# A change to a kernel

A Trainium2 kernel in raw Bass. Each change is traced through the code before it is run; then its result is given, and at the end why.

## The inputs

From the reference program:

~~~python
D_MODEL = 1024
BATCH = 1
SEQ = 2048
DEPTH = 1
EPS = 1e-6
HEAD_DIM = 64
GLA_HEADS = 4
GLA_DK = 48
GLA_DV = 96
GLA_WIDTH = GLA_HEADS * GLA_DV
GLA_GATE_RANK = 16
GLA_GATE_TEMP = 16.0
GLA_CHUNK = 64
LRU_WIDTH = 256
LRU_BLOCKS = 8
LRU_BLOCK = LRU_WIDTH // LRU_BLOCKS
LRU_C = 8.0
LRU_CONV = 4
SWA_HEADS = 6
SWA_WIDTH = SWA_HEADS * HEAD_DIM
DILATED_PATTERNS = ((128, 1), (512, 4), (2048, 16))
SWA_BLOCK = 128
ROPE_THETA = 500000.0
ROPE_DIM = HEAD_DIM // 4
MIX_WIDTH = GLA_WIDTH + LRU_WIDTH + SWA_WIDTH
FFN_DIM = 2816
FFN_CONV = 3
IN_SPLITS = (GLA_HEADS * GLA_DK, GLA_HEADS * GLA_DK, GLA_WIDTH, GLA_WIDTH, GLA_GATE_RANK,
             LRU_WIDTH, LRU_WIDTH, SWA_WIDTH, SWA_WIDTH, SWA_WIDTH)
IN_COLS = sum(IN_SPLITS)
kernel_name = 'hymba_style_gla_rglru_dilated_swa_trunk'
_drawn_inputs = setup_inputs
def setup_inputs(seed: int = 0) -> dict:
    key = jax.random.key(seed)
    ks = jax.random.split(key, 22)
    a0 = jax.random.uniform(ks[12], (DEPTH, LRU_WIDTH), jnp.float32, minval=0.9, maxval=0.999)
    a_base = a0 ** (1.0 / LRU_C)
    lru_lambda = jnp.log(a_base) - jnp.log1p(-a_base)
    return {
        'x': jax.random.normal(ks[0], (BATCH, SEQ, D_MODEL), jnp.float32),
        'norm_mix': _gain(ks[1], (DEPTH, D_MODEL)),
        'w_in': _normal(ks[2], (DEPTH, D_MODEL, IN_COLS), D_MODEL ** -0.5),
        'gla_w_gate': _normal(ks[3], (DEPTH, GLA_GATE_RANK, GLA_HEADS * GLA_DK), GLA_GATE_RANK ** -0.5),
        'gla_b_gate': _normal(ks[4], (DEPTH, GLA_HEADS * GLA_DK), 0.1),
        'gla_norm': _gain(ks[5], (DEPTH, GLA_DV)),
        'lru_conv_w': _normal(ks[6], (DEPTH, LRU_CONV, LRU_WIDTH), LRU_CONV ** -0.5),
        'lru_conv_b': _normal(ks[7], (DEPTH, LRU_WIDTH), 0.02),
        'lru_w_a': _normal(ks[8], (DEPTH, LRU_BLOCKS, LRU_BLOCK, LRU_BLOCK), LRU_BLOCK ** -0.5),
        'lru_b_a': _normal(ks[9], (DEPTH, LRU_WIDTH), 0.1),
        'lru_w_x': _normal(ks[10], (DEPTH, LRU_BLOCKS, LRU_BLOCK, LRU_BLOCK), LRU_BLOCK ** -0.5),
        'lru_b_x': _normal(ks[11], (DEPTH, LRU_WIDTH), 0.1),
        'lru_lambda': lru_lambda,
        'lru_norm': _gain(ks[13], (DEPTH, LRU_WIDTH)),
        'swa_norm': _gain(ks[14], (DEPTH, SWA_WIDTH)),
        'w_out': _normal(ks[15], (DEPTH, MIX_WIDTH, D_MODEL), MIX_WIDTH ** -0.5),
        'norm_ffn': _gain(ks[16], (DEPTH, D_MODEL)),
        'ffn_w_up': _normal(ks[17], (DEPTH, D_MODEL, 2 * FFN_DIM), D_MODEL ** -0.5),
        'ffn_conv_w': _normal(ks[18], (DEPTH, FFN_CONV, 2 * FFN_DIM), FFN_CONV ** -0.5),
        'ffn_conv_b': _normal(ks[19], (DEPTH, 2 * FFN_DIM), 0.02),
        'ffn_w_down': _normal(ks[20], (DEPTH, FFN_DIM, D_MODEL), FFN_DIM ** -0.5),
        'norm_final': _gain(ks[21], (D_MODEL,)),
    }
def setup_inputs(seed=0):
    import zlib
    import numpy as np
    out = dict(_drawn_inputs(seed))
    spreads = {}
    factors = {'gla_b_gate': 4.209, 'lru_b_a': 5.98, 'lru_b_x': 4.622, 'ffn_conv_b': 4.633}
    for name, (base, spread) in spreads.items():
        noise = np.random.default_rng([zlib.crc32(name.encode()), seed]).standard_normal(out[name].shape)
        drawn = base * np.exp(spread * noise) if base else spread * noise
        out[name] = __import__('jax').numpy.asarray(drawn.astype(out[name].dtype))
    for name, factor in factors.items():
        out[name] = (out[name] * factor).astype(out[name].dtype)
    return out
~~~

## The kernel

This version passes the check below. Parts that the changes do not touch are left out, as marked.

~~~python
from contextlib import ExitStack
import numpy as np
import concourse.bass as bass
from concourse import mybir
F32 = mybir.dt.float32
F32R = mybir.dt.float32r
BF16 = mybir.dt.bfloat16
ALU = mybir.AluOpType
ACT = mybir.ActivationFunctionType
AX = mybir.AxisListType
P = 128
D = 1024
KT = D // P
S = 2048
NB = 512
BLOCKS = S // NB
EPS = 1e-6
T_BI, T_BG, T_AQ, T_AK, T_AV, T_AR, T_CQ, T_CK, T_CV = 0, 2, 4, 6, 8, 11, 14, 17, 20
TILES = 23
# ... lines 20 to 24 left out
CH = 128
CHUNKS = S // CH
# ... lines 27 to 34 left out
PROJECTS = TILES * BLOCKS
FIRST = 2 * BLOCKS
LR_AT = [12 + 7 * b for b in range(BLOCKS)]
GL_AT = [45 + 11 * c // 4 for c in range(CHUNKS)]
GL_TURN_AT = [min(max(GL_AT[c] + 5, 54 + c), PROJECTS - 2) for c in range(CHUNKS)]
FRONT_ORIGIN = 165888
STAGED_AT = FRONT_ORIGIN - 12288
# ... lines 42 to 47 stand in the diff
ROTATE = [i ^ 8 if i < 16 else i for i in range(32)]
def free_semaphores(nc, used):
    nc.clear_and_free_semaphores(used)
# ... lines 51 to 59 left out
    return last
def three_passes(pe, out, w_hi, w_lo, x_hi, x_lo, first, last, resumed=False):
    pe.matmul(out, w_hi, x_hi, start=first, stop=False, skip_group_check=resumed)
# ... lines 63 to 69 stand in the diff
        def sb(name, shape, dt=F32):
            return ctx.enter_context(nc.sbuf_tensor(name, shape, dt))
        def sem(name):
            used.append(nc.alloc_semaphore(name))
            return used[-1]
        x_hi = sb("ip_x_hi", [P, KT, S], F32R)
        x_lo = sb("ip_x_lo", [P, KT, S], F32R)
        w_hi = sb("ip_w_hi", [P, 2, KT, P], F32R)
        w_lo = sb("ip_w_lo", [P, 2, KT, P], F32R)
        w_raw = sb("ip_w_raw", [P, KT, P])
        staged = nc.alloc_sbuf_tensor_at("ip_staged", [P, 2, NB], F32, offset=STAGED_AT)
        sb("ip_staged_place", [P, 2, NB])
        rstd = sb("ip_rstd", [P, S])
        MAP = 62464
        sb("front_map", [P, MAP // 4])
        def placed(name, shape, offset, dt=F32):
            return nc.alloc_sbuf_tensor_at(name, shape, dt, offset=FRONT_ORIGIN + offset)
# ... lines 87 to 92 left out
        w_second = nc.alloc_sbuf_tensor_at("ip_w_second", [P, KT, P], F32, offset=STAGED_AT)
# ... lines 94 to 106 left out
        v_tok = placed("gl_v_tok", [P, AW], 22528)
        k_tok = placed("gl_k_tok", [P, GP, P], 24064)
        scores = placed("gl_scores", [P, GH, CH], 25088)
        state = placed("gl_state", [P, 2, GP, 2, DV], 27136)
        w_gate = placed("gl_w_gate", [P, GP, P], 31232)
        keep = placed("gl_keep", [P, 2, CH], 30208, mybir.dt.uint32)
        idf = placed("gl_idf", [P, P], 60192)
        b_gate = placed("gl_b_gate", [P, GP], 32544)
        gl_gain = placed("gl_gain", [P, 3], 32576)
        e_end = placed("gl_e_end", [P, 2, GP], 32608)
        ss = placed("gl_ss", [P, 4, GH], 32640)
        gl_rstd = placed("gl_rstd", [P, 4, GH], 32704)
        lr_x = placed("lr_x", [P, LT, LTAPS - 1 + NB], 32768)
# ... lines 120 to 130 left out
        o_all = placed("gl_o_all", [P, 4, AW], 32768)
        square = placed("gl_square", [P, AW], 38912)
        o_n = placed("gl_o_n", [P, AW], 40448)
# ... lines 134 to 140 stand in the diff
        x_loaded = [sem(f"ip_x_loaded{i}") for i in range(X_RING)]
        x_first_loaded = [sem(f"ip_x_first_loaded{i}") for i in range(3)]
        consts_ready = sem("ip_consts_ready")
# ... lines 144 to 150 left out
        w_loaded = sem("ip_w_loaded")
        w_second_loaded = sem("ip_w_second_loaded")
        w_hi_ready = sem("ip_w_hi_ready")
        w_ready = sem("ip_w_ready")
        product_done = sem("ip_product_done")
# ... lines 156 to 194 left out
        z_copied = sem("gl_z_copied")
# ... lines 196 to 207 left out
        tok_ready = sem("gl_tok_ready")
        scores_done = sem("gl_scores_done")
        scores_ready = sem("gl_scores_ready")
# ... lines 211 to 213 left out
        o_ready = sem("gl_o_ready")
# ... lines 215 to 226 left out
        def blk(b):
            return slice(b * NB, (b + 1) * NB)
# ... lines 229 to 242 left out
        def wait_landed(engine, n):
            engine.wait_ge(stored[n % 2], 16 * (n // 2 + 2))
# ... lines 245 to 247 left out
        def _(sp):
            for p in range(2):
                sp.sem_inc(stored[p], 16)
            def load_weights(t):
# ... lines 252 to 254 left out
                if t > 0:
                    sp.wait_ge(w_ready, 1 if t == 2 else t)
                sp.dma_start(w_raw[:, :, :], w_tiles[t]).then_inc(w_loaded, 16)
# ... lines 258 to 266 left out
            def store(n):
# ... lines 268 to 274 left out
                sp.dma_start(proj_t[t][:, blk(b)], staged[:, n % 2, :]).then_inc(stored[n % 2], 16)
# ... lines 276 to 287 left out
            def lr_load_x(b):
# ... lines 289 to 294 left out
                else:
                    sp.wait_ge(lr_zeroed, 1)
                    sp.dma_start(lr_x[:, :, LTAPS - 1:], proj_t[T_BI:T_BI + LT, :, blk(0)].rearrange("g p s -> p g s")).then_inc(lr_x_in, 16)
            def lr_load_gate(b):
# ... lines 299 to 301 left out
                sp.dma_start(gate[:, :, :], proj_t[T_BG:T_BG + LT, :, blk(b)].rearrange("g p s -> p g s")).then_inc(lr_gate_in, 16)
# ... lines 303 to 311 left out
            def gl_load_low(j):
# ... lines 313 to 316 left out
                sp.dma_start(low_rank[:, j % 2, :], proj_t[T_AQ, :, at]).then_inc(low_loaded[j % 2], 16)
            def gl_load_qkv(j):
# ... lines 319 to 323 left out
                for dst, t, tiles in ((q_in, T_AQ, GP), (k_in, T_AK, GP), (v_in, T_AV, 3)):
                    sp.dma_start(dst[:, j % 2, :, :], proj_t[t:t + tiles, :, at].rearrange("g p s -> p g s")).then_inc(qkv_loaded[j % 2], 16)
            def gl_load_r(j):
                at = slice(j * CH, (j + 1) * CH)
# ... lines 328 to 332 left out
                sp.dma_start(r_in[:, j % 2, :, :], proj_t[T_AR:T_AR + 3, :, at].rearrange("g p s -> p g s")).then_inc(r_loaded[j % 2], 16)
# ... lines 334 to 336 left out
            def load_first_of_attention():
                sp.wait_ge(roped, BLOCKS * (T_CV - T_CQ))
                sp.wait_ge(lr_stored, 16 * BLOCKS)
                wait_landed(sp, BLOCKS * (T_CV - 1))
                sp.dma_start(idb[:, :], ident_bf).then_inc(first_in, 16)
# ... lines 342 to 347 stand in the diff
            sp.wait_ge(x_first_loaded[1], 16)
            load_weights(1)
            sp.wait_ge(x_first_loaded[2], 16)
# ... lines 351 to 354 left out
            for n in range(PROJECTS):
                for j in range(CHUNKS):
# ... lines 357 to 360 left out
                if n % 4 == 2 and 6 <= n and n // 4 + 2 < TILES:
# ... lines 362 to 373 left out
                for j in range(CHUNKS):
                    if n == GL_TURN_AT[j] + 1:
                        gl_store(j)
                    if n == GL_TURN_AT[j]:
# ... lines 378 to 383 stand in the diff
                    store(n - 1)
                if not is_rope(n):
                    store(n)
            sp.wait_ge(lr_stored, 16 * BLOCKS)
            for p in range(2):
                sp.wait_ge(gl_stored[p], 16 * CHUNKS // 2)
        @block.gpsimd
        def _(pool):
# ... lines 392 to 402 left out
            def square_outputs(j):
                pool.wait_ge(o_ready, j + 1)
# ... lines 405 to 418 left out
        def _(act):
            def weights_high(t, p, multiplied):
                if t == 1:
                    act.wait_ge(w_second_loaded, 16)
                else:
                    act.wait_ge(w_loaded, 16 * max(t, 1))
                if multiplied is not None:
                    act.wait_ge(product_done, multiplied)
# ... lines 427 to 493 left out
            def lr_std(b):
                act.wait_ge(lr_sums_done, b + 1)
                act.wait_ge(lr_h_ready, LT * (b + 1))
                act.activation(lr_rstd[:, :], banks[6][:, :], ACT.Sqrt, bias=eps[:, :], scale=1.0 / LW).then_inc(lr_std_ready, 1)
            def gl_gate(j):
# ... lines 499 to 505 left out
                ins.then_inc(z_copied, 1)
                act.wait_ge(z_copied, j + 1)
# ... lines 508 to 527 left out
            def gl_tokens(j):
# ... lines 529 to 533 left out
                act.activation(k_tok[:, :, :], k_bank[:, 0:GP * P].rearrange("p (m k) -> p m k", m=GP), ACT.Copy).then_inc(tok_ready, 1)
            def gl_output(j):
# ... lines 536 to 543 left out
                ins.then_inc(o_ready, 1)
# ... lines 545 to 570 left out
            for n in range(FIRST, PROJECTS + 1):
# ... lines 572 to 578 left out
                for j in range(CHUNKS):
                    if n == GL_AT[j] - 3:
                        gl_gate(j)
                if n % 4 == 0 and n // 4 + 1 < TILES:
# ... lines 583 to 596 left out
                        lr_std(b)
                for j in range(CHUNKS):
                    if n == GL_AT[j] - 3:
# ... lines 600 to 605 stand in the diff
            dve.memset(ones[:, :], 1.0).then_inc(consts_ready, 1)
            dve.memset(eps[:, :], EPS).then_inc(consts_ready, 1)
            def weights_low(t, p):
                dve.wait_ge(w_hi_ready, t + 1)
                dve.tensor_tensor(w_lo[:, p, :, :], raw_of(t)[:, :, :], w_hi[:, p, :, :].bitcast(F32),
                                  ALU.subtract).then_inc(w_ready, 1)
# ... lines 612 to 632 left out
            def drain(n):
                dve.wait_ge(product_done, n + 1)
                dve.wait_ge(stored[n % 2], 16 * (n // 2 + 1))
                at, bank, scale = staged[:, n % 2, :], banks[bank_of(n)][:, :], rstd[:, blk(place(n)[1])]
                if T_CQ <= place(n)[0] < T_CK:
                    dve.scalar_tensor_tensor(out=at, in0=bank, scalar=HD ** -0.5, in1=scale, op0=ALU.mult, op1=ALU.mult).then_inc(bank_free, 1)
                else:
                    dve.tensor_tensor(at, bank, scale, ALU.mult).then_inc(bank_free, 1)
# ... lines 641 to 750 left out
            def gl_mask(j):
# ... lines 752 to 759 left out
                ins.then_inc(scores_ready, 1)
# ... lines 761 to 773 left out
            def gl_sum_squares(j):
# ... lines 775 to 777 left out
                dve.tensor_reduce(ss[:, j % 4, :], square[:, :].rearrange("p (h v) -> p h v", v=DV), AX.X, ALU.add).then_inc(ss_ready, 1)
# ... lines 779 to 809 left out
            for n in range(FIRST, PROJECTS + 1):
# ... lines 811 to 828 left out
                if n % 4 == 1 and n // 4 + 1 < TILES and n >= 9:
# ... lines 830 to 843 left out
                if n < PROJECTS:
                    drain(n)
                if n in GL_AT:
# ... lines 847 to 852 stand in the diff
            def begin(n):
                t, b = place(n)
                if n < FIRST:
                    if b == 0:
                        pe.wait_ge(w_ready, t + 1)
# ... lines 858 to 860 left out
                else:
                    if b == 0:
                        pe.wait_ge(w_ready, t + 1)
# ... lines 864 to 868 left out
            def project(n, first, last):
                t, b = place(n)
                p = t % 2
                ins = product(pe, banks[bank_of(n)][:, :],
# ... lines 873 to 875 left out
                if last == KT:
                    ins.then_inc(product_done, 1)
            def sum_squares(b):
# ... lines 879 to 881 left out
                pe.matmul(banks[SUM_BANK[b]][:, :], ones[:, :], total[:, b % 2, :], start=True, stop=True).then_inc(sum_done, 1)
# ... lines 883 to 900 left out
            def gl_gate(j, turns):
# ... lines 902 to 905 left out
                else:
                    pe.wait_ge(z_copied, j)
                if turns:
                    pe.wait_ge(tok_ready, turns)
# ... lines 910 to 912 left out
            def gl_turn(j, gates):
                pe.wait_ge(factors_ready, j + 1)
                pe.wait_ge(z_copied, gates)
                if j:
                    pe.wait_ge(tok_ready, j)
# ... lines 918 to 922 left out
            def gl_inner(j):
                if j:
                    pe.wait_ge(o_ready, j)
# ... lines 926 to 935 left out
            def gl_update(j):
                pe.wait_ge(tok_ready, j + 1)
# ... lines 938 to 946 left out
            def gl_output(j, m):
                if m == 0:
                    pe.wait_ge(scores_ready, j + 1)
# ... lines 950 to 968 left out
            for n in range(PROJECTS):
# ... lines 970 to 991 left out
                    gl_turn(GL_AT.index(n), gates)
                    turns += 1
                    gl_inner(GL_AT.index(n))
# ... lines 995 to 1000 stand in the diff
SPAN = 128
TILES_0 = S // SPAN
DOUBLE = 8
FIRST_1 = TILES_0 + DOUBLE
TURNS = FIRST_1 + TILES_0
OW = HD + 1
ROW = HEADS * (OW + 1)
NEG = HEADS * OW
CW = HEADS * HD
# ... lines 1010 to 1012 left out
def attention_blocks():
# ... lines 1014 to 1017 left out
            yield 2, r, b
    for b in range(S // (DILATIONS[1] * SPAN)):
# ... lines 1020 to 1026 stand in the diff
        def sb(name, shape, dt=F32):
            return ctx.enter_context(nc.sbuf_tensor("at_" + name, shape, dt))
        def sem(name):
# ... lines 1030 to 1036 stand in the diff
        k_s = sb("k_s", [P, 2, GROUPS, 2 * SPAN])
# ... lines 1038 to 1044 stand in the diff
        inverse = sb("inverse", [P, HEADS, 1])
        o_f = sb("o_f", [P, 2, CW])
        squares = sb("squares", [P, CW])
        ss = sb("ss", [P, 2, 1])
        out = sb("out", [P, 2, GROUPS, NB])
        w_sums = sb("w_sums", [P, W_RING, 4, OC * P])
        masked = nc.alloc_sbuf_tensor_at("at_masked", [P, GROUPS, 2, 2 * SPAN], F32, offset=MASKED)
        def bank(name, n=1):
            return ctx.enter_context(nc.psum_tensor("at_" + name, [P, n * NB], F32))
        s_pair = [bank(f"s{i}", 2)[:, :].rearrange("p (h k) -> p h k", h=2) for i in range(2)]
# ... lines 1055 to 1073 stand in the diff
        pt_odd = sem("pt_odd")
        vt_done = sem("vt_done")
        v_ready = sem("v_ready")
# ... lines 1077 to 1087 left out
        stored = [sem(f"stored{i}") for i in range(4)]
# ... lines 1089 to 1100 left out
        def blk(b):
            return slice(b * NB, (b + 1) * NB)
# ... lines 1103 to 1164 left out
        def _(sp):
            def load_one(b, a, t, landed):
                sp.dma_start(qkv[:, a, :, blk(b)], proj_t[t:t + GROUPS, :, blk(b)].rearrange("g p s -> p g s")).then_inc(landed[b], 16)
            def store_sums(i):
# ... lines 1169 to 1173 left out
                sp.dma_start(rows_of(o_scratch[0 if i < TILES_0 else 1], i), place_of(i)).then_inc(stored[i % 4], 16)
            def store_values(b):
                sp.wait_ge(v_ready, b + 1)
                sp.dma_start(v_scratch[b * SPAN:(b + 1) * SPAN, :], v_tok[:, v_slot(b), :, :].rearrange("p h d -> p (h d)")).then_inc(v_stored, 16)
# ... lines 1178 to 1188 left out
            def load_rows(j):
                m = j - TILES_0
                if j < FIRST_1:
                    for p in range(4):
                        sp.wait_ge(stored[p], stores_below(TILES_0, p))
                else:
                    needed = TILES_0 + 2 * (blocks[j][1] + 1)
                    for p in range(4):
                        sp.wait_ge(stored[p], stores_below(needed, p))
                if m >= R_RING:
                    sp.wait_ge(joined, m - R_RING + 1)
                sp.dma_start(rows[:, m % R_RING, 0:parts(j), :], rows_of(o_scratch[0 if j < FIRST_1 else 1], j)).then_inc(rows_in[m % R_RING], 16)
# ... lines 1201 to 1206 stand in the diff
            def store_weights(i):
                sp.wait_ge(w_summed, 4 * (i + 1))
                sp.dma_start(s_t[i], w_sums[:, i % W_RING, :, :]).then_inc(w_stored[i % W_RING], 16)
            def load_first_of_projection():
                for i in range(W_RING):
                    sp.wait_ge(w_stored[i], 16 * len(range(i, KP, W_RING)))
                sp.dma_start(w_raw[:, 0, :, 0:P], w_slabs[0, :, :, 0:P]).then_inc(w_first_loaded, 16)
                for k in range(4):
                    sp.dma_start(mix_in[:, k, :], mix_t[k, :, blk(0)]).then_inc(mix_loaded[k], 16)
                sp.dma_start(w_raw[:, 0, :, P:2 * P], w_slabs[0, :, :, P:2 * P]).then_inc(w_loaded[0], 16)
                sp.dma_start(mix_fifth[:, :], mix_t[4, :, blk(0)]).then_inc(mix_loaded[4], 16)
                sp.dma_start(w_raw[:, 1, :, :], w_slabs[1]).then_inc(w_loaded[1], 16)
# ... lines 1219 to 1228 stand in the diff
                load_one(b, 1, T_CK, qk_in)
                if b:
                    load_one(b, 2, T_CV, values_in)
            for j in range(TURNS):
# ... lines 1233 to 1247 left out
                if TILES_0 <= j and j + 2 < TURNS:
# ... lines 1249 to 1259 left out
            for p in range(4):
                sp.wait_ge(stored[p], stores_below(FIRST_1, p))
        @block.gpsimd
        def _(pool):
            def stage(j):
                if j >= TILES_0 + 2:
                    pool.wait_ge(scores_ready, GROUPS * (j - 1))
# ... lines 1267 to 1269 left out
                if double(j):
                    for c in range(2):
                        pool.tensor_copy(k_s[:, j % 2, :, c * SPAN:(c + 1) * SPAN], tokens(1, j)[:, :, c, :]).then_inc(staged, 1)
                else:
                    pool.tensor_copy(k_s[:, j % 2, :, 0:SPAN], tokens_before(1, j)).then_inc(staged, 1)
                    pool.tensor_copy(k_s[:, j % 2, :, SPAN:2 * SPAN], tokens(1, j)).then_inc(staged, 1)
                    pool.tensor_copy(q_s[:, j % 2, :, 0:SPAN], tokens(0, j)).then_inc(staged, 1)
# ... lines 1277 to 1320 left out
        def _(act):
            def exps(j, g):
                act.wait_ge(max_ready, GROUPS * j + (g + 1))
                if j:
                    act.wait_ge(pt_done, GROUPS * j + (g - 2))
# ... lines 1326 to 1333 left out
            def turned_odd(i):
                act.wait_ge(pt_done, GROUPS * i + 2)
# ... lines 1336 to 1338 left out
            def take_values(b):
                act.wait_ge(vt_done, b + 1)
# ... lines 1341 to 1345 left out
                act.activation(v_tok[:, v_slot(b), :, 0:HD], v_bank[:, 0:CW].rearrange("p (h d) -> p h d", h=HEADS), ACT.Copy).then_inc(v_ready, 1)
            def stage_queries(j):
# ... lines 1348 to 1350 left out
                if j >= TILES_0 + 2:
                    act.wait_ge(scores_ready, GROUPS * (j - 1))
# ... lines 1353 to 1357 left out
            def norm(i):
# ... lines 1359 to 1363 left out
                act.wait_ge(squared, f + 1)
                act.activation(ss[:, i % 2, :], ss[:, i % 2, :], ACT.Ln, bias=eps[:, :], scale=1.0 / CW).then_inc(ln_ready, 1)
                act.wait_ge(ln_ready, f + 1)
# ... lines 1367 to 1373 stand in the diff
                    exps(j, 0)
                if j < FIRST_1:
                    exps(j, 1)
                if 0 <= j - 1 < TURNS:
                    turned_odd(j - 1)
                if FIRST_1 <= j < TURNS:
                    exps(j, 1)
                if j < TURNS:
                    exps(j, 2)
                if TILES_0 <= j - 1 < TURNS:
# ... lines 1384 to 1388 left out
                if j == TURNS + 1:
                    for k in range(4):
                        act.wait_ge(mix_loaded[k], 16)
                        act.activation(mix_even_hi[:, k, :], mix_in[:, k, :], ACT.Copy).then_inc(even_hi_ready, 1)
                if FIRST_1 <= j - 2 < TURNS:
                    norm(j - 2)
                if j == TURNS - 1:
                    act.wait_ge(w_first_loaded, 16)
                    act.activation(w_first[:, 0, :, :], w_raw[:, 0, :, 0:P], ACT.Copy).then_inc(first_hi_ready, 1)
        @block.vector
        def _(dve):
            dve.memset(eps[:, :], EPS).then_inc(cleared, 1)
            def maxima(j, g):
                dve.wait_ge(scores_ready, GROUPS * j + (g + 1))
# ... lines 1403 to 1407 left out
                if double(j):
                    dve.tensor_reduce(neg[:, j % 2, :, 2 * g:2 * g + 2].rearrange("p c h -> p h c"), at.rearrange("p h (c k) -> p h c k", c=2),
                                      AX.X, ALU.max, negate=True).then_inc(max_ready, 1)
                elif j < FIRST_1:
                    dve.tensor_reduce(neg[:, j % 2, 0, 2 * g:2 * g + 2], at[:, :, 0:width(j)], AX.X, ALU.max, negate=True).then_inc(max_ready, 1)
                else:
                    dve.wait_ge(probs_ready, GROUPS * (j - 1) + g + 1)
# ... lines 1415 to 1418 left out
                    ins.then_inc(max_ready, 1)
            def turned_even(i, g):
                dve.wait_ge(pt_done, GROUPS * i + (g + 1))
# ... lines 1422 to 1424 left out
            def find_low(i):
                m, n = i - TILES_0, parts(i)
                dve.wait_ge(rows_in[m % R_RING], 16 * (m // R_RING + 1))
                dve.wait_ge(max_ready, GROUPS * (i + 1))
                for p in (i % 2, i % 2 + 2):
                    dve.wait_ge(stored[p], stores_below(min(i, FIRST_1), p))
# ... lines 1431 to 1434 left out
            def take_sums(i):
                dve.wait_ge(o_done, i + 1)
                if i < TILES_0:
                    if i >= 4:
                        dve.wait_ge(stored[i % 4], 16 * (i // 4))
                    dve.tensor_copy(sums_at(i), o_pair[:, 0:1, 0:NEG]).then_inc(o_taken, 1)
                    dve.wait_ge(max_ready, GROUPS * (i + 1))
                    dve.tensor_copy(place_of(i)[:, 0, NEG:ROW], neg[:, i % 2, 0, :]).then_inc(neg_saved, 1)
                else:
# ... lines 1444 to 1446 left out
                    else:
                        for p in (i % 2, i % 2 + 2):
                            dve.wait_ge(stored[p], stores_below(min(i, FIRST_1), p))
                    dve.tensor_tensor(per_head(sums_at(i)), per_head(o_pair[:, 0:parts(i), 0:NEG]), weight_of(i, 0), ALU.mult).then_inc(o_taken, 1)
            def take_outputs(i):
# ... lines 1452 to 1456 left out
                if r == 0 and b >= 2:
                    dve.wait_ge(out_stored[b % 2], 16 * (b // 2))
                dve.tensor_tensor(out[:, b % 2, :, r::4], v_bank[:, 0:CW].rearrange("p (g i) -> p g i", g=GROUPS),
                                  gain[:, :].unsqueeze(2).to_broadcast([P, GROUPS, SPAN]), ALU.mult).then_inc(out_ready, 1)
            def normalise(i):
# ... lines 1462 to 1466 left out
                dve.reciprocal(inverse[:, :, :], total[:, :, HD:OW]).then_inc(inverted, 1)
# ... lines 1468 to 1470 left out
                dve.tensor_tensor(o_f[:, i % 2, :].rearrange("p (h d) -> p h d", d=HD), total[:, :, 0:HD],
                                  inverse[:, :, :].to_broadcast([P, HEADS, HD]), ALU.mult).then_inc(o_f_ready, 1)
            def first_low():
                dve.wait_ge(first_hi_ready, 1)
                dve.tensor_tensor(w_first[:, 1, :, :], w_raw[:, 0, :, 0:P], w_first[:, 0, :, :].bitcast(F32), ALU.subtract)
            def even_low(k):
                dve.wait_ge(even_hi_ready, k + 1)
                if k == 0:
# ... lines 1479 to 1485 stand in the diff
                if j < TURNS:
                    maxima(j, 1)
                if FIRST_1 <= j - 2 < TURNS:
                    normalise(j - 2)
                if 0 <= j - 1 < TURNS:
# ... lines 1491 to 1493 left out
                if j < TURNS:
                    maxima(j, 2)
                if TILES_0 <= j - 1 < TURNS:
                    find_low(j - 1)
                if j == TURNS:
                    first_low()
                    take_outputs(j - 3)
                if 0 <= j - 1 < TURNS:
                    take_sums(j - 1)
            take_outputs(TURNS - 2)
            normalise(TURNS - 1)
            for k in range(3):
                even_low(k)
            take_outputs(TURNS - 1)
# ... lines 1508 to 1523 stand in the diff
                if g == 0:
                    if pat == 0:
# ... lines 1526 to 1533 left out
                if GROUPS * j + g >= GROUPS * FIRST_1 + 2:
                    pe.wait_ge(max_ready, GROUPS * j + g - 1)
                elif GROUPS * j + g >= 2:
                    pe.wait_ge(probs_ready, GROUPS * j + g - 1)
                at = mask[:, 2 if double(j) else 1 if b else 0, :]
                to = scores_at(j, g)
                if j < FIRST_1:
                    for hh in range(2):
                        pe.matmul(to[:, hh, 0:width(j)], idb[:, :], at[:, 0:width(j)], start=True, stop=False)
                n = width(j) // parts(j)
                for c in range(parts(j)):
                    for hh in range(2):
                        heads = slice(HD * hh, HD * (hh + 1))
# ... lines 1547 to 1553 left out
                ins.then_inc(scores_ready, 1)
            def turn_probs(i, g):
                pe.wait_ge(probs_ready, GROUPS * i + (g + 1))
# ... lines 1557 to 1563 left out
            def sums(i, g):
# ... lines 1565 to 1574 left out
                for hh in range(2):
                    h = 2 * g + hh
                    for half in range(1 if first(i) else 2):
                        to = o_pair[:, half if double(i) else 0, h * OW:(h + 1) * OW]
                        at = slice((2 * hh + half) * SPAN, (2 * hh + half + 1) * SPAN)
                        ins = pe.matmul(to, probs_t[:, g, at], v_tok[:, v_half(i, half), h, :], start=half == 0 or double(i),
                                        stop=half == 1 or double(i) or first(i))
                if g == GROUPS - 1:
                    ins.then_inc(o_done, 1)
            def turn_outputs(i):
# ... lines 1585 to 1589 left out
                    pe.wait_ge(o_taken, FIRST_1)
                for g in range(GROUPS):
                    ins = pe.transpose(v_bank[:, g * SPAN:(g + 1) * SPAN], o_f[:, i % 2, g * SPAN:(g + 1) * SPAN], idf[:, :])
# ... lines 1593 to 1604 stand in the diff
                    turn_probs(j - 1, 2)
                if now:
# ... lines 1607 to 1613 stand in the diff
                if last:
                    sums(j - 1, 2)
def shape_constants():
    def bf16_bits(v):
        return (np.ascontiguousarray(v).view(np.uint32) >> 16).astype(np.uint16)
    rot = HD // 4
# ... lines 1620 to 1623 left out
    for head in range(2):
        lo = slice(head * HD, head * HD + rot // 2)
        hi = slice(head * HD + rot // 2, head * HD + rot)
        rope[lo, 0] = rope[hi, 0] = np.cos(angle)
        rope[lo, 1], rope[hi, 1] = -np.sin(angle), np.sin(angle)
    q = np.arange(SPAN)[:, None]
    k = np.arange(SPAN)[None, :]
    masks = np.full((P, 3, 2 * SPAN), -1e30, np.float32)
    masks[:, 0, :SPAN] = np.where(k <= q, 0.0, -1e30)
    masks[:, 1, :SPAN] = np.where(k >= q, 0.0, -1e30)
    masks[:, 1, SPAN:] = np.where(k <= q, 0.0, -1e30)
    masks[:, 2, :SPAN] = masks[:, 2, SPAN:] = np.where(k <= q, 0.0, -1e30)
    ident = np.eye(P, dtype=np.float32)
# ... lines 1637 to 1643 left out
HB = HALF // NB
# ... lines 1645 to 1653 left out
def output_projection(nc, block, used, mix_t, x_t, w_slabs, norm_gain, rstd, x2_t, h_t, origin, w_loaded, mix_loaded, out_stored,
                      w_raw, mix_in, w_first, mix_fifth, mix_even,
                      x2_stored, h_in, slab_in, slabs, h_raw, h_lo, h_hi, slab, slab_sums, slot, squares, total):
    with ExitStack() as ctx:
        def sb(name, shape, dt=F32):
            return ctx.enter_context(nc.sbuf_tensor("op_" + name, shape, dt))
        def sem(name):
            used.append(nc.alloc_semaphore("op_" + name))
            return used[-1]
        sb("map", [P, 217600 // 4])
        def placed(name, shape, offset, dt=F32):
            return nc.alloc_sbuf_tensor_at("op_" + name, shape, dt, offset=origin + offset)
# ... lines 1666 to 1676 left out
        banks = [ctx.enter_context(nc.psum_tensor(f"op_bank{i}", [P, NB], F32)) for i in range(4)]
# ... lines 1678 to 1682 left out
        w_ready = sem("w_ready")
# ... lines 1684 to 1686 left out
        product_done = sem("product_done")
# ... lines 1688 to 1701 left out
        def blk(b):
            return slice(b * NB, (b + 1) * NB)
        def mix_at(n):
            return mix_fifth[:, :] if n == 4 else mix_in[:, n % RING, :]
        def mix_known(engine, n):
            if n == 4:
                engine.wait_ge(mix_loaded[4], 16)
            else:
                engine.wait_ge(mix_loaded[n % RING], 16 * (n // RING + (0 if n % RING == 0 and n else 1)))
        @block.sync
        def _(sp):
            def load_weights(n):
                sp.wait_ge(w_ready, n - 1)
                sp.dma_start(w_raw[:, n % 2, :, :], w_slabs[n]).then_inc(w_loaded[n % 2], 16)
            def load_mix(b, ks=range(KT)):
                for k in ks:
                    n = KT * b + k
                    sp.wait_ge(mix_ready, n - RING + 1)
                    if k == 5:
                        sp.wait_ge(out_stored[b % 2], 16 * (b // 2 + 1))
                    sp.dma_start(mix_at(n), mix_t[k, :, blk(b)]).then_inc(mix_loaded[n % RING], 16)
            def load_x(b):
# ... lines 1724 to 1726 left out
                if b == 2:
                    sp.wait_ge(product_done, 2)
                    sp.wait_ge(mix_ready, 5)
                sp.dma_start(xs[b], x_t[:, :, blk(b)]).then_inc(x_loaded[b % 2], 16)
            def load_first_of_ffn():
                sp.wait_ge(product_done, KT * 3)
# ... lines 1733 to 1741 left out
            def load_first_slabs():
                sp.wait_ge(w_ready, OUT_SLABS)
# ... lines 1744 to 1776 left out
        def _(act):
            def second_high():
                act.wait_ge(w_loaded[0], 16)
                act.activation(w_hi[:, :, P:2 * P], w_raw[:, 0, :, P:], ACT.Copy).then_inc(second_hi_ready, 1)
            def weights_high(n):
                act.wait_ge(w_loaded[n % 2], 16 * (n // 2 + 1))
                to = slice(n * 2 * P, (n + 1) * 2 * P if n else P)
                act.activation(w_hi[:, :, to], w_raw[:, n % 2, :, :] if n else w_raw[:, 0, :, 0:P], ACT.Copy).then_inc(w_hi_ready, 1)
            def high(b, ks):
                if b >= 2 and ks[0] == 0:
                    act.wait_ge(product_done, KT * (b - 1))
# ... lines 1788 to 1978 left out
def conv_ffn(nc, block, used, op_product_done, op_added, op_first_low_ready, op_slab_summed, op_summed, op_square_ready, x2_t, h_t, slabs, w_down, conv, gains, rstd, a_t, s_t, t_t, out_t, origin, x2_stored, h_in, slab_in,
             b_raw, b_lo, b_hi_first, raw, s12, ring_first, op_squares, op_total):
    with ExitStack() as ctx:
        def sb(name, shape, dt=F32):
            return ctx.enter_context(nc.sbuf_tensor("ff_" + name, shape, dt))
        def sem(name):
            used.append(nc.alloc_semaphore("ff_" + name))
            return used[-1]
# ... lines 1987 to 1992 left out
        def placed(name, shape, offset, dt=F32):
            return nc.alloc_sbuf_tensor_at("ff_" + name, shape, dt, offset=origin + offset)
# ... lines 1995 to 2016 left out
        banks = [ctx.enter_context(nc.psum_tensor(f"ff_bank{i}", [P, NB], F32)) for i in range(8)]
        out_rstd = rstd[:, 0:HALF]
        total = rstd[:, HALF:S]
        consts_in = sem("consts_in")
# ... lines 2021 to 2034 left out
        product_done = sem("product_done")
# ... lines 2036 to 2064 left out
        out_stored = [sem(f"out_stored{b}") for b in range(HB)]
        X, Y, Z, SUM = (0, 5), (1, 6), (2, 7), (4, 3)
# ... lines 2067 to 2109 left out
        def blk(b):
            return slice(b * NB, (b + 1) * NB)
# ... lines 2112 to 2507 left out
        def _(dve):
# ... lines 2509 to 2596 left out
            def drain(half, d):
# ... lines 2598 to 2600 left out
                for i in range(OC):
# ... lines 2602 to 2607 left out
                    dve.tensor_tensor(at, banks[OC * DOWN[q][2] + i][:, :], at, ALU.add).then_inc(drained, 1)
# ... lines 2609 to 2675 left out
        def _(pe):
            def multiply(half, m):
# ... lines 2678 to 2680 left out
                o, bank, first = {"A00": (B00, X, True), "S1": (T1, Y, True), "S2": (T2, X, False), "A01": (B10, Z, True),
                                  "S3": (T3, X, False), "A11": (T4, X, False), "S4": (B11, Y, False)}[name]
                pe.wait_ge(w_lo_ready, M + 1)
                if half and g < 2 and first:
                    pe.wait_ge(drained, OC * (GROUPS_OF_DRAINS - 2) + bank[g] + 1)
# ... lines 2686 to 2706 left out
                ins.then_inc(product_done, 1)
# ... lines 2708 to 2726 left out
            def sum_squares(half, b):
                pe.wait_ge(drained, OC * GROUPS_OF_DRAINS * half + OC * (5 - b) + SUM[b] % OC + 1)
                pe.wait_ge(totalled, 4 * OC * half + OC * (4 - b))
                pe.matmul(banks[SUM[b]][:, :], ones[:, :], total[:, blk(b)], start=True, stop=True).then_inc(sum_done, 1)
            for half in range(HALVES):
                for m in range(USES):
# ... lines 2733 to 2737 left out
                    if half == 0 and m == 0:
# ... lines 2739 to 2743 left out
                        pe.matmul(banks[3][:, :], ones[:, :], op_squares[:, 1, :], start=False, stop=True).then_inc(op_sum_done, 1)
# ... lines 2745 to 2750 left out
            bank = banks[SUM[0]][:, :]
# ... lines 2752 to 2754 left out
            for i in range(OC):
                pe.wait_ge(square_ready, 7 * OC + i + 1)
                pe.matmul(bank, ones[:, :], squares[:, i % 2, :], start=False, stop=i == OC - 1).then_inc(tail_summed, 1)
# ... lines 2758 to 2761 left out
def program(nc, t, out_t):
    proj_t = nc.dram_tensor("proj_t", [TILES, P, S], F32, kind="Internal").ap()
# ... lines 2764 to 2772 left out
    def ffn_placed(name, shape, offset, dt=F32):
        return nc.alloc_sbuf_tensor_at("ff_" + name, shape, dt, offset=FFN_ORIGIN + offset)
# ... lines 2775 to 2779 left out
    def sem(name):
        across.append(nc.alloc_semaphore(name))
        return across[-1]
# ... lines 2783 to 2788 stand in the diff
    w_first_loaded = sem("op_w_first_loaded")
    mix_loaded = [sem(f"op_mix_loaded{i}") for i in range(5)]
    out_stored = [sem(f"at_out_stored{i}") for i in range(2)]
# ... lines 2792 to 2794 left out
    def placed(name, shape, offset, dt=F32):
        return nc.alloc_sbuf_tensor_at("op_" + name, shape, dt, offset=FFN_ORIGIN + offset)
    op_places = [placed("w_raw", [P, 2, KT, 2 * P], OP_W_RAW), placed("mix_in", [P, 4, NB], OP_MIX_IN),
                 placed("w_first", [P, 2, KT, P], 143872, F32R), placed("mix_fifth", [P, NB], 152064),
                 [placed(f"mix_even_{name}", [P, KT, NB], OP_MIX_EVEN + 16384 * i, F32R) for i, name in enumerate(("hi", "lo"))]]
    with ExitStack() as ctx:
# ... lines 2801 to 2809 stand in the diff
        rstd = ctx.enter_context(nc.sbuf_tensor("ffn_rstd", [P, S], F32))
        block = ctx.enter_context(nc.Block())
        taken_over = output_projection(nc, block, across, mix_t, t["x_t"], t["w_out"], t["gains"][:, 0, :], rstd, x2_t, h_t, FFN_ORIGIN, w_loaded, mix_loaded, out_stored,
# ... lines 2813 to 2819 left out
def kernel(**inputs):
# ... lines 2821 to 2827 left out
    sizes = (GH * DK, GH * DK, AW, AW, RANK, LW, LW, HEADS * HD, HEADS * HD, HEADS * HD)
# ... lines 2829 to 2864 left out
~~~

## The check

Each version is built for the chip and then run in the instruction-level simulator with its race detector on. The run must end, and the outputs must be finite and agree with the reference within bounds. A version can fail by a data race, a semaphore race, a deadlock, NaN or inf, wrong values, a read of memory that it has not written, or a refusal by the build. The simulator fills memory that was never written with NaN and refuses most reads of bytes that still belong to an earlier tile.

## Change 1, to the kernel above

~~~diff
--- before.py
+++ after.py
@@ -42,6 +42,8 @@
 X_RING = 3
 QK_FIRST = FRONT_ORIGIN + 45088
 ATTENTION_CONSTS = FRONT_ORIGIN + 61056
+NEG_AT = FRONT_ORIGIN + 60736
+V_FIRST_AT = 145408
 MASKED = 188416
 LARGEST = float(np.finfo(np.float32).max)
 HD = 64
@@ -63,7 +65,7 @@
     pe.matmul(out, w_hi, x_lo, start=False, stop=False, skip_group_check=resumed)
     return pe.matmul(out, w_lo, x_hi, start=False, stop=last, skip_group_check=resumed)
 def mixer_front(nc, x_t, norm_gain, w_tiles, rope, proj_t, gate_w, gate_b, causal, ident, gla_gain, lr_consts, lr_gate_w, mix_t,
-                stored, first_in, qk_first, idb, ident_bf, mask, masks):
+                stored, first_in, qk_first, idb, ident_bf, mask, masks, v_first, v_first_in, neg, first_scores_ready, first_max_ready):
     with ExitStack() as ctx:
         used = []
         ctx.callback(free_semaphores, nc, used)
@@ -134,7 +136,10 @@
         r_in = placed("gl_r_in", [P, 2, 3, CH], 41984)
         tables = placed("rp_tables", [P, 2, 2, NB], 45088)
         turned_pair = placed("rp_turned_pair", [P, 2, NB], 53280)
-        banks = [ctx.enter_context(nc.psum_tensor(f"ip_bank{i}", [P, NB], F32)) for i in range(8)]
+        pairs = [ctx.enter_context(nc.psum_tensor(f"ip_pair{i}", [P, 2 * NB], F32)) for i in range(2)]
+        singles = [ctx.enter_context(nc.psum_tensor(f"ip_bank{i}", [P, NB], F32)) for i in range(4)]
+        banks = singles[0:2] + [pairs[1][:, 0:NB], pairs[1][:, NB:], pairs[0][:, 0:NB], pairs[0][:, NB:]] + singles[2:4]
+        first_scores = [pair[:, :].rearrange("p (h k) -> p h k", h=2)[:, :, 0:SPAN] for pair in pairs]
         v_bank, k_bank, st_bank, turn_bank = banks[2], banks[3], banks[6], banks[7]
         s_bank = banks[4:6]
         gain_in = sem("ip_gain_in")
@@ -342,6 +347,11 @@
                 sp.dma_start(mask[:, :, :], masks).then_inc(first_in, 16)
                 for a, t in ((0, T_CQ), (1, T_CK)):
                     sp.dma_start(qk_first[:, a, :, :], proj_t[t:t + GROUPS, :, blk(0)].rearrange("g p s -> p g s")).then_inc(first_in, 16)
+            def load_first_values():
+                wait_landed(sp, BLOCKS * (T_CV + 2))
+                sp.wait_ge(product_done, BLOCKS * (TILES - 1))
+                sp.wait_ge(w_ready, TILES)
+                sp.dma_start(v_first[:, :, :], proj_t[T_CV:T_CV + GROUPS, :, blk(0)].rearrange("g p s -> p g s")).then_inc(v_first_in, 16)
             sp.dma_start(gain[:, :], norm_gain).then_inc(gain_in, 16)
             load_weights(0)
             load_x(0)
@@ -378,6 +388,8 @@
                         gl_load_r(j)
                 if n == BLOCKS * T_CV + 4:
                     load_first_of_attention()
+                if n == PROJECTS - 2:
+                    load_first_values()
                 if is_rope(n + 1):
                     load_tables(n + 1)
                 if is_rope(n - 1):
@@ -600,6 +612,7 @@
                         gl_exps(j)
                     if n == GL_AT[j] + 3:
                         gl_std(j)
+            act.preload_act_table_set("natural_log_exp_and_others")
         @block.vector
         def _(dve):
             dve.sem_inc(bank_free, 8)
@@ -847,6 +860,8 @@
                     gl_mask(GL_AT.index(n))
                 if is_rope(n):
                     turn_pairs(n)
+            dve.wait_ge(first_scores_ready, 1)
+            dve.tensor_reduce(neg[:, 0, 0, 0:2], first_scores[0], AX.X, ALU.max, negate=True).then_inc(first_max_ready, 1)
         @block.tensor
         def _(pe):
             pe.wait_ge(consts_ready, 2)
@@ -995,6 +1010,17 @@
                 if n + 4 in GL_AT:
                     gl_gate(GL_AT.index(n + 4), turns)
                     gates += 1
+            pe.wait_ge(first_in, 64)
+            pe.wait_ge(o_ready, CHUNKS)
+            pe.wait_ge(tok_ready, CHUNKS)
+            pe.wait_ge(z_copied, CHUNKS)
+            for g in range(2):
+                for hh in range(2):
+                    pe.matmul(first_scores[g][:, hh, :], idb[:, :], mask[:, 0, 0:SPAN], start=True, stop=False)
+                for hh in range(2):
+                    heads = slice(HD * hh, HD * (hh + 1))
+                    ins = pe.matmul(first_scores[g][:, hh, :], qk_first[heads, 0, g, 0:SPAN], qk_first[heads, 1, g, 0:SPAN], start=False, stop=True)
+                ins.then_inc(first_scores_ready, 1)
 HEADS = 6
 GROUPS = HEADS // 2
 DILATIONS = (1, 4, 16)
@@ -1020,7 +1046,7 @@
         for r in range(DILATIONS[1]):
             yield 1, r, b
 def dilated_attention(nc, proj_t, ident, swa_gain, v_scratch, o_scratch, mix_t, w_down, s_t,
-                      proj_stored, first_in, qk_first, idb, mask, w_slabs, w_loaded, w_first_loaded, mix_loaded, out_stored, w_raw, mix_in, w_first, mix_fifth, mix_even_hi, mix_even_lo):
+                      proj_stored, first_in, qk_first, idb, mask, v_first, v_first_in, neg, scores_ready, max_ready, w_slabs, w_loaded, w_first_loaded, mix_loaded, out_stored, w_raw, mix_in, w_first, mix_fifth, mix_even_hi, mix_even_lo):
     with ExitStack() as ctx:
         used = []
         ctx.callback(free_semaphores, nc, used)
@@ -1030,7 +1056,8 @@
             used.append(nc.alloc_semaphore("at_" + name))
             return used[-1]
         qkv = sb("qkv", [P, 3, GROUPS, S])
-        idf = sb("idf", [P, P])
+        idf = nc.alloc_sbuf_tensor_at("at_idf", [P, P], F32, offset=FRONT_ORIGIN + 60192)
+        sb("idf_place", [P, P])
         gain = sb("gain", [P, GROUPS])
         eps = sb("eps", [P, 1])
         q_s = sb("q_s", [P, 2, GROUPS, 2 * SPAN])
@@ -1038,7 +1065,7 @@
         v_tok = sb("v_tok", [P, V_RING, HEADS, OW])
         probs = sb("probs", [P, GROUPS, 4 * SPAN])
         probs_t = sb("probs_t", [P, GROUPS, 4 * SPAN])
-        neg = sb("neg", [P, 2, 2, HEADS])
+        sb("neg_place", [P, 2, 2, HEADS])
         o_sb = sb("o_sb", [P, 2, 2, ROW])
         rows = sb("rows", [P, R_RING, 2, ROW])
         weight = sb("weight", [P, 2, 2, 2, HEADS])
@@ -1055,19 +1082,16 @@
         t_bank = [bank(f"t{i}") for i in range(2)]
         o_pair = bank("o", 2)[:, :].rearrange("p (c k) -> p c k", c=2)
         o_bank, v_bank = o_pair[:, 0, :], o_pair[:, 1, :]
-        consts_in = sem("consts_in")
         gain_in = sem("gain_in")
         ones_set = sem("ones_set")
         w_in = [sem(f"w_in{i}") for i in range(W_RING)]
         w_summed = sem("w_summed")
         w_stored = [sem(f"w_stored{i}") for i in range(W_RING)]
         qk_in = [sem(f"qk_in{b}") for b in range(BLOCKS)]
-        values_in = [sem(f"values_in{b}") for b in range(BLOCKS)]
+        values_in = [v_first_in] + [sem(f"values_in{b}") for b in range(1, BLOCKS)]
         cleared = sem("cleared")
         q_staged = sem("q_staged")
         staged = sem("staged")
-        scores_ready = sem("scores_ready")
-        max_ready = sem("max_ready")
         probs_ready = sem("probs_ready")
         pt_done = sem("pt_done")
         pt_even = sem("pt_even")
@@ -1201,6 +1225,8 @@
             def load_weights(i):
                 if i >= W_RING:
                     sp.wait_ge(w_stored[i % W_RING], 16 * (i // W_RING))
+                if i == 0:
+                    sp.wait_ge(vt_done, 4)
                 for m in range(2):
                     sp.dma_start(w_sums[:, i % W_RING, 2 * m:2 * m + 2, :], w_down[m, 2 * i:2 * i + 2].rearrange("k p c -> p k c")
                                  ).then_inc(w_in[i % W_RING], 16)
@@ -1219,10 +1245,8 @@
             def store_out(b):
                 sp.wait_ge(out_ready, 4 * (b + 1))
                 sp.dma_start(mix_t[5:8, :, blk(b)].rearrange("g p s -> p g s"), out[:, b % 2, :, :]).then_inc(out_stored[b % 2], 16)
-            sp.dma_start(idf[:, :], ident).then_inc(consts_in, 16)
             for p in range(2):
                 sp.wait_ge(proj_stored[p], 16 + 16 * PROJECTS // 2)
-            load_one(0, 2, T_CV, values_in)
             sp.dma_start(gain[:, :], swa_gain).then_inc(gain_in, 16)
             for b in range(BLOCKS):
                 load_one(b, 0, T_CQ, qk_in)
@@ -1367,7 +1391,6 @@
                 act.activation(ss[:, i % 2, :], ss[:, i % 2, :], ACT.Exp, scale=-0.5).then_inc(rstd_ready, 1)
                 act.wait_ge(rstd_ready, f + 1)
                 act.activation(o_f[:, i % 2, :], o_f[:, i % 2, :], ACT.Copy, scale=ss[:, i % 2, :]).then_inc(scaled, 1)
-            act.preload_act_table_set("natural_log_exp_and_others")
             act.wait_ge(cleared, 1)
             for j in range(TURNS + 5):
                 if j < TURNS:
@@ -1479,7 +1502,7 @@
                     dve.wait_ge(probs_ready, GROUPS * TURNS)
                 dve.tensor_tensor(mix_even_lo[:, k, :], mix_in[:, k, :], mix_even_hi[:, k, :].bitcast(F32), ALU.subtract)
             for j in range(TURNS + 1):
-                if j < TURNS:
+                if 0 < j < TURNS:
                     maxima(j, 0)
                 if 0 <= j - 1 < TURNS:
                     turned_even(j - 1, 0)
@@ -1508,16 +1531,14 @@
             even_low(3)
         @block.tensor
         def _(pe):
-            pe.wait_ge(first_in, 64)
             def turn_values(b):
                 if b % 4 == 0:
                     pe.wait_ge(values_in[b // 4], 16)
-                if b == 0:
-                    pe.wait_ge(consts_in, 16)
                 if b:
                     pe.wait_ge(v_ready, b)
+                at = v_first if b < 4 else qkv[:, 2, :, :]
                 for g in range(GROUPS):
-                    ins = pe.transpose(v_bank[:, g * SPAN:(g + 1) * SPAN], qkv[:, 2, g, b * SPAN:(b + 1) * SPAN], idf[:, :])
+                    ins = pe.transpose(v_bank[:, g * SPAN:(g + 1) * SPAN], at[:, g, b * SPAN:(b + 1) * SPAN], idf[:, :])
                 ins.then_inc(vt_done, 1)
             def scores(j, g):
                 pat, r, b = blocks[j]
@@ -1593,12 +1614,14 @@
                 ins.then_inc(turned_out, 1)
             for j in range(TURNS + 4):
                 now, last = j < TURNS, 0 <= j - 1 < TURNS
-                if now:
+                if now and j:
                     scores(j, 0)
                 if last:
                     turn_probs(j - 1, 0)
-                if now:
+                if now and j:
                     scores(j, 1)
+                if j == 0:
+                    turn_values(j)
                 if last:
                     turn_probs(j - 1, 1)
                     sums(j - 1, 0)
@@ -1607,7 +1630,7 @@
                     scores(j, 2)
                 if last:
                     sums(j - 1, 1)
-                if j < TILES_0:
+                if 0 < j < TILES_0:
                     turn_values(j)
                 if FIRST_1 <= j - 3 < TURNS:
                     turn_outputs(j - 3)
@@ -2783,6 +2806,11 @@
     proj_stored = [sem(f"ip_stored{i}") for i in range(2)]
     first_in = sem("at_first_in")
     qk_first = nc.alloc_sbuf_tensor_at("at_qk_first", [P, 2, GROUPS, NB], F32, offset=QK_FIRST)
+    v_first = nc.alloc_sbuf_tensor_at("at_v_first", [P, GROUPS, NB], F32, offset=V_FIRST_AT)
+    v_first_in = sem("at_v_first_in")
+    neg = nc.alloc_sbuf_tensor_at("at_neg", [P, 2, 2, HEADS], F32, offset=NEG_AT)
+    scores_ready, max_ready = sem("at_scores_ready"), sem("at_max_ready")
+    handed_over = (v_first, v_first_in, neg, scores_ready, max_ready)
     idb = nc.alloc_sbuf_tensor_at("at_idb", [P, P], BF16, offset=ATTENTION_CONSTS)
     mask = nc.alloc_sbuf_tensor_at("at_mask", [P, 3, 2 * SPAN], BF16, offset=ATTENTION_CONSTS + 256)
     w_loaded = [sem(f"op_w_loaded{i}") for i in range(2)]
@@ -2801,9 +2829,9 @@
         ctx.enter_context(nc.sbuf_tensor("pad_to_1k", [P, 224], F32))
         mixer_front(nc, t["x_t"], t["norm_mix"], t["w_in"], t["rope"], proj_t, t["gla_w_gate"], t["gla_b_gate"], t["causal"], t["ident"],
                     t["gla_norm"], t["lru"], t["lru_w"], mix_t,
-                    proj_stored, first_in, qk_first, idb, t["ident_bf"].bitcast(BF16), mask, t["masks"].bitcast(BF16))
+                    proj_stored, first_in, qk_first, idb, t["ident_bf"].bitcast(BF16), mask, t["masks"].bitcast(BF16), *handed_over)
         dilated_attention(nc, proj_t, t["ident"], t["swa_norm"], v_scratch, o_scratch, mix_t, t["w_down"], s_t,
-                          proj_stored, first_in, qk_first, idb, mask,
+                          proj_stored, first_in, qk_first, idb, mask, *handed_over,
                           t["w_out"], w_loaded, w_first_loaded, mix_loaded, out_stored, *op_places[0:4], *op_places[4])
     with ExitStack() as ctx:
         ctx.callback(free_semaphores, nc, across)
~~~

### Trace

1. Hunks in order.
- Constants `NEG_AT` and `V_FIRST_AT`; new `mixer_front` parameters.
- PSUM: `pairs` and `singles` replace eight banks; `first_scores` is added.
- SP: `load_first_values` at n == PROJECTS-2 (n = 90).
- ACT: the table preload moves to the end of the front.
- DVE: one reduce at the end of the front, into `neg`.
- PE: four waits and the scores of turn 0, groups 0 and 1.
- Attention: `idf` becomes an alias at FRONT_ORIGIN+60192; `neg`, `scores_ready`, `max_ready` and `v_first_in` are handed in; `consts_in` is gone.
- `load_weights(0)` gains a wait on `vt_done` 4; the loads of ident and of values block 0 go; `maxima(0,0)`, `scores(0,0)` and `scores(0,1)` are skipped; `turn_values(0)` moves earlier; `turn_values(b<4)` reads `v_first`.
- `program`: allocations and calls.

2. Which bytes does `v_first` cover? It is 3·512·4 = 6144 bytes, 145408..151552. Working back from STAGED_AT = 153600: `w_raw` is 4096 bytes, 149504..153600; `w_lo` is 8192 bytes, 141312..149504, so slot 0 is 141312..145408 and slot 1 is 145408..149504. `v_first` covers all of `w_lo` slot 1 and the lower half of `w_raw`.

3. Are those bytes dead when the DMA is issued? Tile 21 (p = 1) is the last to use `w_lo[1]`, at n = 84..87. `sp.wait_ge(product_done, BLOCKS * (TILES - 1))` is 88, so product 87 is complete. Tile 22 has p = 0 and ends exactly at 145408. `w_raw` is last read for tile 22, by ACT and then by DVE; DVE waits `w_hi_ready` t+1 before its subtract, and `w_ready` reaches 23 only after that subtract. `sp.wait_ge(w_ready, TILES)` closes it.

4. Is the source landed? The DMA reads block 0 of tiles 20, 21 and 22, stored at n = 80, 84 and 88, all on `stored[0]`. `wait_landed(sp, 88)` asks for 16·(44+2) = 736. The initial 16 plus stores 0, 2, ..., 88 (45 of them) gives 16·46 = 736, and store 90 comes later in the same SP trip. The value can only be met with all 45 complete, so the Trainium skill's DMA-page warning about two DMAs sharing a semaphore does not bite.

5. Can SP block for ever at n = 90? `weights_low(22)` comes at n = 85 on DVE (85 % 4 = 1, 85//4+1 = 22). Product 87 needs only drains whose staged slots are freed by stores issued before this point; even the later drain(89) needs only `stored[1]` ≥ 720, which store 87 brings, and drain(90) needs 736, which store 88 brings. No cycle appears.

6. PSUM map. Allocation order gives pair0 = physical 0,1; pair1 = 2,3; singles = 4..7. So `banks[0:2]` are physical 4,5; `banks[2:4]` are 2,3; `banks[4:6]` are 0,1; `banks[6:8]` are 6,7. In attention `s_pair[0]` and `s_pair[1]` are allocated first, at 0,1 and 2,3. Both sides name the same banks. The views are [P, 512] slices indexed like tensors.

7. Are the front's readers of pair0 and pair1 finished? pair1 holds `v_bank` and `k_bank`, read by ACT up to `tok_ready`; `pe.wait_ge(tok_ready, CHUNKS)` covers them. pair0 is `s_bank`; its DVE reader increments `scores_ready`, which PE already waited for at 16 in `gl_output(15, 0)`. `o_ready` and `z_copied` at 16 cover the output and gate results wherever they sit. The definition of `bank_of` and the last output transposes are left out. Two `singles` remain for the projections, and `turn_bank` and `st_bank` are outside the pairs, so the printed lines show no conflict.

8. Operands of the early scores. `first_in` 64 is four DMAs: idb, mask and two of `qk_first`. Each hh has its own bank: mask matmul with start, then q·k with stop, so no start clears another group; the PSUM page's zero region is one bank. Heads are partitions 0..63 or 64..127 for both operands. Mask row 0, width 128, suits block 0 of pattern 0. The pair g = 0 reaches DVE after increment 1, while g = 1 writes physical 2,3: different banks from the 0,1 that DVE reads.

9. Counts afterwards. The front leaves `scores_ready` = 2 and `max_ready` = 1. Attention: `maxima(0,1)` waits 2; `scores(0,2)` waits `probs_ready` 1 and brings 3; `maxima(0,2)` waits 3; turn 1 group 0 waits 4. `exps(0,0)` waits `max_ready` 1. The skips match one for one (`if now and j`, `if 0 < j < TURNS`). Both semaphores live in `across`, so the front's clear does not touch them.

10. `neg`: 96 bytes at 226624..226720, between idf's end (226080+512 = 226592) and 226944. The reduce writes [P, 2] from [P, 2, 128], as the j = 0 branch of `maxima` did. Does a left-out constant of the front sit at 60736..60832 of the map? Those placements are not printed; the printed ones stay clear.

11. `idf` alias: the bytes are written in the front under `gl_idf`, with the same [P, P] F32 shape, for PE's transposes there. PE is the reader in attention and already waited for that load in the front. Does anything overwrite them? The attention bump buffers excluding v_tok, rows and w_sums end near 124.5 KB; `masked` ends at 194560 and `qk_first` at 223264. The `mix_even` offset is not printed; an overlap with the last `turn_outputs` cannot be shown.

12. `v_first` life in attention. PE waits `values_in[0]` = `v_first_in` ≥ 16. It is read for b = 0..3; b = 4 onward reads `qkv[:, 2]`, loaded for blocks 1..3 by `if b:`. Patterns 1 and 2 take values through `v_scratch`, and the printed `tokens` calls use a = 0,1, so unloaded `qkv[:, 2, :, 0:512]` has no printed reader. What overwrites `v_first`? At least `w_sums` slot 0, by the wait's design, and `sp.wait_ge(vt_done, 4)` orders that. The ring lengths are left out, so the exact start cannot be totalled.

13. Could that wait hang? `vt_done` 4 comes at PE j = 3. It needs `v_ready` 3 and turns 0..2. `take_sums(i)` needs a store only from i = 4, and all qkv loads precede SP's loop. A hang would need a value ring shorter than four; that constant is not printed.

14. `turn_values(0)` before `scores(0,2)`: it writes `v_bank` (physical 7), idle at j = 0, and still precedes `sums(0,·)`. The removed `first_in` and `consts_in` waits are covered by PE's front waits. ACT's preload follows the last `gl_std` at n = 89; Copy is in every table set, by the ScalarE page.

15. Weighing. The riskiest new access is the `v_first` DMA over `w_lo[1]` and `w_raw`; it closes on `product_done` 88 and `w_ready` 23. What remains open rests on unseen placements (`neg`, `idf`, the start of `w_sums`), and no printed line breaks them. The forecast is a pass; a data race would be next.

Verdict before the run: it passes the check (chance of passing: 80 in 100).

### Result

The version read memory that it had not written, or went out of bounds.

~~~text
RuntimeError: Attempt to read data for sbuf tensor at_idf_6648 (id: 86) accessed memory that's potentially conflicting with
  - gl_idf_95 (line 88, 
~~~

## Why change 1 failed

Another version passed the same check. Against the failing version (the hunks that bear on the fault; 2 others are left out):

~~~diff
--- before.py
+++ after.py
@@ -42,7 +42,8 @@
 X_RING = 3
 QK_FIRST = FRONT_ORIGIN + 45088
 ATTENTION_CONSTS = FRONT_ORIGIN + 61056
-NEG_AT = FRONT_ORIGIN + 60736
+IDENT_AT = ATTENTION_CONSTS + 1792
+NEG_AT = ATTENTION_CONSTS + 2304
 V_FIRST_AT = 145408
 MASKED = 188416
 LARGEST = float(np.finfo(np.float32).max)
@@ -112,7 +113,6 @@
         state = placed("gl_state", [P, 2, GP, 2, DV], 27136)
         w_gate = placed("gl_w_gate", [P, GP, P], 31232)
         keep = placed("gl_keep", [P, 2, CH], 30208, mybir.dt.uint32)
-        idf = placed("gl_idf", [P, P], 60192)
         b_gate = placed("gl_b_gate", [P, GP], 32544)
         gl_gain = placed("gl_gain", [P, 3], 32576)
         e_end = placed("gl_e_end", [P, 2, GP], 32608)
@@ -136,7 +136,6 @@
         r_in = placed("gl_r_in", [P, 2, 3, CH], 41984)
         tables = placed("rp_tables", [P, 2, 2, NB], 45088)
         turned_pair = placed("rp_turned_pair", [P, 2, NB], 53280)
-        pairs = [ctx.enter_context(nc.psum_tensor(f"ip_pair{i}", [P, 2 * NB], F32)) for i in range(2)]
         singles = [ctx.enter_context(nc.psum_tensor(f"ip_bank{i}", [P, NB], F32)) for i in range(4)]
         banks = singles[0:2] + [pairs[1][:, 0:NB], pairs[1][:, NB:], pairs[0][:, 0:NB], pairs[0][:, NB:]] + singles[2:4]
         first_scores = [pair[:, :].rearrange("p (h k) -> p h k", h=2)[:, :, 0:SPAN] for pair in pairs]
@@ -1056,7 +1055,6 @@
             used.append(nc.alloc_semaphore("at_" + name))
             return used[-1]
         qkv = sb("qkv", [P, 3, GROUPS, S])
-        idf = nc.alloc_sbuf_tensor_at("at_idf", [P, P], F32, offset=FRONT_ORIGIN + 60192)
         sb("idf_place", [P, P])
         gain = sb("gain", [P, GROUPS])
         eps = sb("eps", [P, 1])
@@ -1078,7 +1076,7 @@
         masked = nc.alloc_sbuf_tensor_at("at_masked", [P, GROUPS, 2, 2 * SPAN], F32, offset=MASKED)
         def bank(name, n=1):
             return ctx.enter_context(nc.psum_tensor("at_" + name, [P, n * NB], F32))
-        s_pair = [bank(f"s{i}", 2)[:, :].rearrange("p (h k) -> p h k", h=2) for i in range(2)]
+        s_pair = [pair[:, :].rearrange("p (h k) -> p h k", h=2) for pair in pairs]
         t_bank = [bank(f"t{i}") for i in range(2)]
         o_pair = bank("o", 2)[:, :].rearrange("p (c k) -> p c k", c=2)
         o_bank, v_bank = o_pair[:, 0, :], o_pair[:, 1, :]
@@ -2808,9 +2806,11 @@
     qk_first = nc.alloc_sbuf_tensor_at("at_qk_first", [P, 2, GROUPS, NB], F32, offset=QK_FIRST)
     v_first = nc.alloc_sbuf_tensor_at("at_v_first", [P, GROUPS, NB], F32, offset=V_FIRST_AT)
     v_first_in = sem("at_v_first_in")
+    pairs = []
     neg = nc.alloc_sbuf_tensor_at("at_neg", [P, 2, 2, HEADS], F32, offset=NEG_AT)
     scores_ready, max_ready = sem("at_scores_ready"), sem("at_max_ready")
-    handed_over = (v_first, v_first_in, neg, scores_ready, max_ready)
+    idf = nc.alloc_sbuf_tensor_at("gl_idf", [P, P], F32, offset=IDENT_AT)
+    handed_over = [idf, v_first, v_first_in, neg, pairs, scores_ready, max_ready]
     idb = nc.alloc_sbuf_tensor_at("at_idb", [P, P], BF16, offset=ATTENTION_CONSTS)
     mask = nc.alloc_sbuf_tensor_at("at_mask", [P, 3, 2 * SPAN], BF16, offset=ATTENTION_CONSTS + 256)
     w_loaded = [sem(f"op_w_loaded{i}") for i in range(2)]
@@ -2827,6 +2827,7 @@
                  [placed(f"mix_even_{name}", [P, KT, NB], OP_MIX_EVEN + 16384 * i, F32R) for i, name in enumerate(("hi", "lo"))]]
     with ExitStack() as ctx:
         ctx.enter_context(nc.sbuf_tensor("pad_to_1k", [P, 224], F32))
+        pairs += [ctx.enter_context(nc.psum_tensor(f"at_s{i}", [P, 2 * NB], F32)) for i in range(2)]
         mixer_front(nc, t["x_t"], t["norm_mix"], t["w_in"], t["rope"], proj_t, t["gla_w_gate"], t["gla_b_gate"], t["causal"], t["ident"],
                     t["gla_norm"], t["lru"], t["lru_w"], mix_t,
                     proj_stored, first_in, qk_first, idb, t["ident_bf"].bitcast(BF16), mask, t["masks"].bitcast(BF16), *handed_over)
~~~

The change drops the attention's own load, `sp.dma_start(idf[:, :], ident)`, and points a second tensor at the front's bytes: `idf = nc.alloc_sbuf_tensor_at("at_idf", [P, P], F32, offset=FRONT_ORIGIN + 60192)`. The front had allocated the same 512 bytes, 226080 to 226592, as `gl_idf`. Nothing is ever written under `at_idf`. The first reader is likely the `pe.transpose(..., idf[:, :])` in `turn_values(0)`, and the message names exactly this pair, `at_idf` against `gl_idf`.

The deciding rule comes from the check's own text: most reads are refused when the bytes "still belong to an earlier tile". Equal address, shape and contents do not help.

The repair deletes both allocations. It makes one `idf` in `program`, at `IDENT_AT`, and hands it to both phases, so the writer and the readers use one tensor. That cures the ownership fault. The same repair also moves `neg` and shares `pairs`, which the message does not name.

A chip has no tensor names. The front's PE work likely used that identity already (those lines are left out), and the message still gives `gl_idf` as the holder, so at that first read likely only the checker objects. No chip run was made, and the message is cut off after that name and a line number.

The passing kernel was protected by a separate `at_idf` with its own load and the wait on `consts_in`.

The trace in hindsight. Step 11 went wrong. It says of `idf` that the bytes "are written in the front under `gl_idf`", and then asks only whether anything overwrites them. It had the two names in hand and took equal bytes and shape as enough. The check's rule on earlier tiles, beside the printed `placed("gl_idf", [P, P], 60192)` and the new `"at_idf"`, decided it before the run.

Step 6 has the same gap: "Both sides name the same banks". The early scores were written through `ip_pair0` and `ip_pair1`, while `exps` and `maxima(0, 1)` would read through `at_s0` and `at_s1`. That is likely a second refusal, not run. The passing version lacks it, since `pairs` is allocated once in `program` and `s_pair` is built from it.

The figure of 124.5 KB in step 11 has no sum behind it. The counts of steps 3, 4 and 5 hold on a recount, 736 and 720 included. Step 15 listed `idf` as open only for its placement, not its name, and its claim that no printed line breaks the open points was false for `idf`.

To carry over. When a change replaces a load by reusing bytes that an earlier phase wrote, in SBUF or PSUM, check that the later read goes through the same tensor object as the write. Under this check most reads through a second tensor at the same address are refused while the bytes still belong to the first.
